# A change to a kernel

A Trainium2 kernel in raw Bass. Each change is traced through the code before it is run; then its result is given, and at the end why.

## The inputs

From the reference program:

~~~python
D_MODEL = 1024
BATCH = 1
SEQ = 1024
DEPTH = 1
BLOCK = 128
HEAD_DIM = 64
A_HEADS = 4
A_QK = 32
A_V = 2 * A_QK
B_QHEADS = 4
B_KVHEADS = 2
B_WINDOW = 128
C_PATTERNS = ((128, 1), (512, 4), (2048, 16))
C_HEADS = 4
D_HEADS = 4
D_TOPK_MAX = 256
IDX_HEADS = 8
IDX_DIM = 32
REL_BUCKETS = 32
REL_MAX_DIST = 2048
A_BIAS0 = 0
B_BIAS0 = A_BIAS0 + A_HEADS
C_BIAS0 = B_BIAS0 + B_QHEADS
D_BIAS0 = C_BIAS0 + len(C_PATTERNS) * C_HEADS
N_BIAS_HEADS = D_BIAS0 + D_HEADS
N_BRANCH = 4
BRANCH_WIDTH = 256
N_EXPERTS = 16
N_GROUPS = 4
EXPERTS_PER_GROUP = N_EXPERTS // N_GROUPS
TOP_K = 2
GROUP_SCORE_TOPK = 2
D_FF_EXPERT = 256
MOE_BLOCK = 128
DEEPNORM_ALPHA = (2 * DEPTH) ** 0.25
DEEPNORM_BETA = (8 * DEPTH) ** -0.25
IN_WIDTH = sum(w for _, w in IN_SPLITS)
kernel_name = 'hybrid_gated_four_mixer_deepnorm_moe'
_drawn_inputs = setup_inputs
def setup_inputs(seed: int = 0) -> dict:
    key = jax.random.key(seed)
    ks = jax.random.split(key, 21)
    L, D, E, F = DEPTH, D_MODEL, N_EXPERTS, D_FF_EXPERT
    def nrm(k, shape, s):
        return jax.random.normal(k, shape, jnp.float32) * s
    return {
        'x': nrm(ks[0], (BATCH, SEQ, D), 1.0),
        'c': nrm(ks[1], (BATCH, D), 1.0),
        'rel_table': nrm(ks[2], (REL_BUCKETS, N_BIAS_HEADS), 0.5),
        'w_router': nrm(ks[3], (D, E), D ** -0.5),
        'b_router': nrm(ks[4], (E,), 0.01),
        'w_ada': nrm(ks[5], (L, D, 6 * D), 0.1 * D ** -0.5),
        'b_ada': nrm(ks[6], (L, 6 * D), 0.01),
        'w_in': nrm(ks[7], (L, D, IN_WIDTH), D ** -0.5),
        'a_lambda_q': nrm(ks[8], (L, 2, A_QK), 0.1),
        'a_lambda_k': nrm(ks[9], (L, 2, A_QK), 0.1),
        'a_subln_g': 1.0 + nrm(ks[10], (L, A_V), 0.01),
        'b_sinks': nrm(ks[11], (L, B_QHEADS), 0.5),
        'w_branch': nrm(ks[12], (L, N_BRANCH, BRANCH_WIDTH, D), BRANCH_WIDTH ** -0.5),
        'w_out': nrm(ks[13], (L, D, D), DEEPNORM_BETA * D ** -0.5),
        'ln1_g': 1.0 + nrm(ks[14], (L, D), 0.01),
        'ln1_b': nrm(ks[15], (L, D), 0.01),
        'w_exp_gate': nrm(ks[16], (L, E, D, F), D ** -0.5),
        'w_exp_up': nrm(ks[17], (L, E, D, F), D ** -0.5),
        'w_exp_down': nrm(ks[18], (L, E, F, D), DEEPNORM_BETA * F ** -0.5),
        'ln2_g': 1.0 + nrm(ks[19], (L, D), 0.01),
        'ln2_b': nrm(ks[20], (L, D), 0.01),
    }
def setup_inputs(seed=0):
    import zlib
    import numpy as np
    out = dict(_drawn_inputs(seed))
    spreads = {}
    factors = {'a_subln_g': 7.229, 'b_sinks': 23.08, 'ln2_g': 32.247, 'ln2_b': 33.487}
    for name, (base, spread) in spreads.items():
        noise = np.random.default_rng([zlib.crc32(name.encode()), seed]).standard_normal(out[name].shape)
        drawn = base * np.exp(spread * noise) if base else spread * noise
        out[name] = __import__('jax').numpy.asarray(drawn.astype(out[name].dtype))
    for name, factor in factors.items():
        out[name] = (out[name] * factor).astype(out[name].dtype)
    return out
~~~

## The kernel

This version passes the check below. Parts that the changes do not touch are left out, as marked.

~~~python
import math
from contextlib import ExitStack
import numpy as np
import concourse.bass as bass
from concourse import mybir
F32 = mybir.dt.float32
ALU = mybir.AluOpType
ACT = mybir.ActivationFunctionType
AX = mybir.AxisListType
P = 128
D = 1024
S = 1024
KT = D // P
NT = S // P
HALF = 512
HD = 64
NE = 16
FF = 256
ALPHA = 2.0 ** 0.25
EPS = 1e-5
LAM0 = 0.8 - 0.6 * math.exp(0.0)
TOPK = 256
MASKED = -1.0e30
TAKEN = -3.0e38
LOWEST = -3.4e38
SPLITS = (("a_q", 256), ("a_k", 256), ("a_v", 256), ("b_q", 256), ("b_k", 128), ("b_v", 128),
          ("c_q", 768), ("c_k", 768), ("c_v", 768), ("d_q", 256), ("d_k", 64), ("d_v", 64),
          ("i_q", 256), ("i_k", 32), ("i_w", 8), ("gate", 4096))
COL = {}
for _n, _w in SPLITS:
    COL[_n] = sum(w for _, w in SPLITS[:len(COL)])
IN_WIDTH = sum(w for _, w in SPLITS)
TABLES = (("A", 0, 1024, 1023, 1, 1023), ("B", 4, 256, 255, 1, 127), ("C0", 8, 256, 255, 1, 128),
# ... lines 34 to 38 left out
TAB_W = _o
def table_constants():
    onehot = np.zeros((32, TAB_W), np.float32)
    mask = np.zeros((4, TAB_W), np.float32)
# ... lines 43 to 51 left out
    sel = np.zeros((4, 2, P), np.float32)
    for h in range(4):
        sel[h, h // 2, (h % 2) * 64:(h % 2) * 64 + 64] = 1.0
    blockones = np.zeros((P, P), np.float32)
    blockones[:64, :64] = blockones[64:, 64:] = 1.0 / 64
    tri = np.where(np.arange(P)[None, :] <= np.arange(P)[:, None], 0.0, MASKED).astype(np.float32)
    iota = np.broadcast_to(np.arange(16, dtype=np.float32) - 99.0, (P, 16)).copy()
    return dict(onehot=onehot, tabmask=mask, headsel=sel.reshape(4, 256), blockones=blockones,
                ident=np.eye(P, dtype=np.float32), causal=tri, iota=iota)
N_TAB = sum(-(-(x[2] + P) // HALF) for x in TABLES)
def build(nc, t, out, scratch):
    ctx = ExitStack()
    with ctx:
        def sb(name, shape, dt=F32):
            return ctx.enter_context(nc.sbuf_tensor(name, shape, dt))
        def sem(name):
            return ctx.enter_context(nc.semaphore(name))
        KB = 256
        uT_ = sb("uT", [P, KT, S])
        oT_ = sb("oT", [P, 4, 2, S])
        ring_ = sb("ring", [P, 2, KT * HALF])
        qkv_ = sb("qkv", [P, 32 * KB])
        strips_ = sb("strips", [P, 30 * KB])
        SR = sb("SR", [P, 4, S])
        PT = sb("PT", [P, 2, S])
        isel = sb("isel", [P, 4224])
        ident = sb("ident_sb", [P, P])
# ... lines 79 to 83 left out
        modT = sb("modT", [P, 48])
# ... lines 85 to 97 left out
        stats = sb("stats", [P, 2, 2, 6])
        mv = sb("mv", [P, 2, 2])
        sd = sb("sd", [P, 2])
        uT, oT = uT_, oT_
        ring = [ring_[:, i, :].rearrange("p (k n) -> p k n", k=KT) for i in range(2)]
        qT = qkv_[:, 0:2 * S].rearrange("p (a s) -> p a s", a=2)
        kT = qkv_[:, 2 * S:4 * S].rearrange("p (a s) -> p a s", a=2)
        V = qkv_[:, 4 * S:6 * S].rearrange("p (t n) -> p t n", t=NT)
# ... lines 106 to 109 left out
        yacc = xn
        x1 = oT_[:, :, :, :].rearrange("p a b s -> p (a b) s")
        vT = uT_
# ... lines 113 to 117 left out
        rows = strips_[:, 0:6 * S].rearrange("p (r s) -> p r s", r=6)
        pb = [ctx.enter_context(nc.psum_tensor(f"pb{i}", [P, HALF], F32)) for i in range(2)]
        psS = [ctx.enter_context(nc.psum_tensor(f"psS{i}", [P, S], F32)) for i in range(2)]
        psT = ctx.enter_context(nc.psum_tensor("psT", [P, S], F32))
        HSLOT = SR[:, 0:2, :].rearrange("p a (f s) -> p a f s", f=2)
        SIG = SR[:, 2:4, :].rearrange("p a (b s) -> p (a b) s", b=2)
        route = strips_[:, 6 * S:6 * S + 11 * P].rearrange("p (r t e) -> p r t e", r=11, t=NT)
        small = strips_[:, 6 * S + 11 * P:6 * S + 12 * P]
        pair = [(psT[:, 0:HALF], psT[:, HALF:S]), (pb[0][:], pb[1][:])]
# ... lines 127 to 160 left out
        y_ready, y_taken, x1_ready = sem("y_ready"), sem("y_taken"), sem("x1_ready")
        var_ready, sd_ready = sem("var_ready"), sem("sd_ready")
        logit_ready, logit_max, logit_exp, route_ready = (sem(n) for n in ("logit_ready", "logit_max", "logit_exp", "route_ready"))
        e_in, e_used = [sem("e_in0"), sem("e_in1")], sem("e_used")
        gu_ready, gu_taken, gsig_ready = sem("gu_ready"), sem("gu_taken"), sem("gsig_ready")
        h_ready, h_used = sem("h_ready"), sem("h_used")
        down_ready, down_taken = sem("down_ready"), sem("down_taken")
        fin_ready, out_done = sem("fin_ready"), sem("out_done")
        phase = sem("phase")
        dve_step, act_step = sem("dve_step"), sem("act_step")
        w = t["w_in"][0]
# ... lines 172 to 174 left out
        PROJ = {}
        def branch_chunks(name, q, k, v):
            PROJ[name] = len(chunks)
            chunks.append([(w, q, 256, 0)] + k)
            chunks.append([v])
# ... lines 180 to 187 left out
        ORDER = ("B", "C0", "C1", "C2", "A", "D")
        VCOLS = {"A": 256, "B": 128, "C0": 256, "C1": 256, "C2": 256, "D": 64}
        KCOLS = {"A": 2, "B": 2, "C0": 2, "C1": 2, "C2": 2, "D": 1}
        BASE = {"B": 0, "C0": 32, "C1": 64, "C2": 96, "A": 128, "D": 192}
        N_IDX = 8 * (NT - 2)
# ... lines 193 to 203 left out
        def pt_banks(k0, k1):
            return -(-(k1 - k0) // 4)
# ... lines 206 to 211 left out
        def bias_strip(name, h, n):
            if name in "AD":
                return stripAD[:, h, S - n:S]
            if name == "B":
                return stripB[:, h, 256 - n:256]
            g = int(name[1])
            return stripC[g][:, h, 256 - n:256] if g < 2 else stripC[g][:, h, 0:P]
        def idx_tile(j):
            at = sum((i + 1) * P for i in range(2, j))
            return isel[:, at:at + (j + 1) * P]
        def tile_tokens(ap, name, j):
            if name == "C1":
                return ap.rearrange("p (a r) -> p r a", r=4)[:, j // 2, (j % 2) * P:(j % 2) * P + P]
            if name == "C2":
                return ap.rearrange("p (a r) -> p r a", r=8)[:, j, :]
            return ap[:, j * P:(j + 1) * P]
        def half_in_order(dst, src, name, hf):
            if name in ("C1", "C2"):
                r = 4 if name == "C1" else 8
                n = HALF // r
                return (dst.rearrange("p (r a) -> p r a", r=r)[:, :, hf * n:(hf + 1) * n],
                        src.rearrange("p (a r) -> p r a", r=r))
            return dst[:, hf * HALF:(hf + 1) * HALF], src
        def rows_to_tokens(dst, src, name, hf):
            if name in ("C1", "C2"):
                r = 4 if name == "C1" else 8
                return (dst.rearrange("p (a r) -> p r a", r=r)[:, hf * r // 2:(hf + 1) * r // 2, :],
                        src.rearrange("p (r a) -> p r a", r=r // 2))
            return dst[:, hf * HALF:(hf + 1) * HALF], src
        RAW = {"A": 0, "B": 1, "C0": 2, "C1": 0, "C2": 3, "D": 3}
        def stand(eng, n):
            eng.drain().then_inc(phase, 1)
            eng.wait_ge(phase, 5 * n)
        onehot = SR[0:32, :, :].rearrange("p r s -> p (r s)")[:, 0:TAB_W]
        relt = PT[0:32, 0, 0:24]
        bcols = SR[:, 0:2, :].rearrange("p r (c n) -> p (r c n)", n=64)
        fac = [SR[0:4, g, :] for g in range(3)]
        fmax = SR[0:4, 3, :]
        fden = [PT[0:4, 0, :], PT[0:4, 1, :], bm[0:4, 0, :]]
        N_CONST = 15
        def down_w(e):
            return isel[:, (e % 2) * 2 * S:(e % 2 + 1) * 2 * S].rearrange("p (k n) -> p k n", k=2)
        OUTS = {"A": 16 + 6 + NT + 5 * (8 + NT + 32)}
        block = ctx.enter_context(nc.Block())
        @block.sync
        def _(sp):
            for a, b in ((ident[:], t["ident"]), (causal[:], t["causal"]), (bones[:], t["blockones"]),
# ... lines 259 to 267 left out
                         (sink[:], t["b_sinks"][0:1, :].broadcast_to([P, 4]))):
                sp.dma_start(a, b, allow_slow_non_contiguous=True).then_inc(const_in, 16)
            def chunk(n):
                if n >= 2:
                    sp.wait_ge(w_used, n - 1)
                for src, c0, wd, at in chunks[n]:
                    sp.dma_start(ring[n % 2][:, :, at:at + wd],
                                 src[:, c0:c0 + wd].rearrange("(k p) n -> p k n", p=P)).then_inc(w_landed[n % 2], 16)
            chunk(0)
            chunk(1)
# ... lines 278 to 286 left out
            def strip(dst, name, h, s):
                width = {x[0]: x[2] for x in TABLES}[name]
                c0 = TAB_OFF[name] + P - 1
                src = scratch["shifted"][h, 0:P * (TAB_W + P)].rearrange("(p n) -> p n", p=P)[:, c0:c0 + width]
                sp.dma_start(dst, src).then_inc(s, 16)
# ... lines 292 to 296 left out
            for n in range(2, PROJ["D"]):
                chunk(n)
                if n == 13:
                    sp.wait_ge(mod_ready, 1)
                    for r, c0 in ((0, 16), (1, 40)):
                        sp.dma_start(scratch["gates"][r].rearrange("(k p) -> p k", p=P), modT[:, c0:c0 + 8],
                                     allow_slow_non_contiguous=True).then_inc(gcols_out, 16)
            sp.wait_ge(a_biased, 1)
            for h in range(4):
# ... lines 306 to 310 left out
            for r, src in enumerate((scratch["gates"][0:1, :], t["ln1_g"], t["ln1_b"],
                                     scratch["gates"][1:2, :], t["ln2_g"], t["ln2_b"])):
                sp.dma_start(rows[:, r, :], src.broadcast_to([P, D])).then_inc(rows_in, 16)
            for d in range(KT):
                if d >= 2:
# ... lines 316 to 321 left out
                                 t["w_branch"][0, b, :, d * P:(d + 1) * P].rearrange("(k p) n -> p k n", p=P)
                                 ).then_inc(wb_in[d % 2], 16)
            stand(sp, 2)
            for hf in range(2):
                sp.dma_start(ring[hf], t["w_out"][0][:, hf * HALF:(hf + 1) * HALF]
                             .rearrange("(k p) n -> p k n", p=P)).then_inc(wo_in, 16)
            for j in range(NT):
                if j >= 2:
                    sp.wait_ge(x1_ready, j - 1)
                sp.dma_start(SR[:, j % 2, :], t["x"][0, j * P:(j + 1) * P, :]).then_inc(xr_in[j % 2], 16)
            stand(sp, 3)
            sp.dma_start(PT[:, 0, 0:P].rearrange("p (k e) -> p k e", k=KT),
                         t["w_router"].rearrange("(k p) e -> p k e", p=P)).then_inc(router_in, 16)
            sp.dma_start(PT[:, 0, P:P + NE], t["b_router"].rearrange("(a n) -> a n", a=1).broadcast_to([P, NE])
                         ).then_inc(router_in, 16)
            for e in range(NE):
                if e >= 2:
                    sp.wait_ge(e_used, e - 1)
                for at, name in ((0, "w_exp_gate"), (FF, "w_exp_up")):
                    sp.dma_start(ring[e % 2][:, :, at:at + FF],
                                 t[name][0, e].rearrange("(k p) n -> p k n", p=P)).then_inc(e_in[e % 2], 16)
                sp.dma_start(down_w(e), t["w_exp_down"][0, e].rearrange("(k p) n -> p k n", p=P)
                             ).then_inc(e_in[e % 2], 16)
            for j in range(NT):
                sp.wait_ge(fin_ready, j + 1)
                sp.dma_start(out[0, j * P:(j + 1) * P, :], yacc[:, j, :]).then_inc(out_done, 16)
            sp.wait_ge(out_done, 16 * NT)
        @block.tensor
        def _(pe):
            mm = nc.tensor.matmul
# ... lines 352 to 357 left out
            def landed(n):
                pe.wait_ge(w_landed[n % 2], 16 * sum(len(chunks[i]) for i in range(n % 2, n + 1, 2)))
            def bank():
                if n_out >= 2:
                    pe.wait_ge(out_taken, n_out - 1)
                return pb[n_out % 2]
            def norm_bank():
                if n_norm >= 2:
                    pe.wait_ge(norm_taken, n_norm - 1)
                return psT[:, (n_norm % 2) * HALF:(n_norm % 2 + 1) * HALF]
# ... lines 368 to 583 left out
                    last = mm(psT[:, j * NE:(j + 1) * NE], vT[:, k, j * P:(j + 1) * P],
                              PT[:, 0, k * NE:(k + 1) * NE], start=(k == 0), stop=(k == KT - 1))
            last.then_inc(logit_ready, 1)
            n = m = 0
            for e in range(NE):
                pe.wait_ge(e_in[e % 2], 48 * (e // 2 + 1))
                for hf in range(2):
                    for f in range(2):
                        if n >= 2:
                            pe.wait_ge(gu_taken, n - 1)
                        for g in range(2):
                            for k in range(KT):
                                last = mm(psS[n % 2][:, g * HALF:(g + 1) * HALF],
                                          ring[e % 2][:, k, g * FF + f * P:g * FF + (f + 1) * P],
                                          vT[:, k, hf * HALF:(hf + 1) * HALF], start=(k == 0), stop=(k == KT - 1))
                        last.then_inc(gu_ready, 1)
                        n += 1
                if e == 0:
                    pe.wait_ge(route_ready, 1)
                for hf in range(2):
                    pe.wait_ge(h_ready, 4 * e + 2 * hf + 2)
                    for j in range(4 * hf, 4 * hf + 4):
                        if m >= 2:
                            pe.wait_ge(down_taken, m - 1)
                        for c in range(2):
                            for f in range(2):
                                last = mm(pair[m % 2][c], HSLOT[:, hf, f, (j % 4) * P:(j % 4 + 1) * P],
                                          down_w(e)[:, f, c * HALF:(c + 1) * HALF], start=(f == 0), stop=(f == 1))
                        last.then_inc(down_ready, 1)
                        m += 1
                    pe.drain().then_inc(h_used, 1)
                pe.drain().then_inc(e_used, 1)
        @block.scalar
        def _(act):
            fn = nc.scalar.activation
            n_out = n_self = n_pt = n_vT = 0
            def take(dst, src, scale=1.0, bias=None):
                nonlocal n_out
                act.wait_ge(out_ready, n_out + 1)
                if bias is None:
                    ins = fn(dst, src, ACT.Copy, scale=scale)
                else:
                    ins = fn(dst, src, ACT.Identity, scale=scale, bias=bias)
                ins.then_inc(out_taken, 1)
                n_out += 1
            def nxt():
                return pb[n_out % 2]
            act.wait_ge(const_in, 16 * N_CONST)
            fn(cT[:, 1, :], cT[:, 0, :], ACT.Exp, scale=-1.0).then_inc(act_step, 1)
            act.wait_ge(lam_sum, 1)
            fn(lam[:, 0:2], psT[:, HALF:HALF + 2], ACT.Exp).then_inc(lam_exp, 1)
            act.wait_ge(mod_ready, 1)
            for k in range(KT):
                for hf in range(2):
# ... lines 638 to 682 left out
                def take_output(i):
                    h, j, k0, k1 = todo[i]
                    dst = tile_tokens(oT[:, RAW[name], h // 2, :], name, j)
                    take(dst[(h % 2) * 64:(h % 2) * 64 + 64], nxt()[0:64, 0:P])
# ... lines 687 to 712 left out
            def take_vT(j):
                nonlocal n_out
                for hf in range(2):
                    act.wait_ge(out_ready, n_out + 1)
                    for q in range(4):
                        k = 4 * hf + q
                        ins = fn(vT[:, k, j * P:(j + 1) * P], pb[n_out % 2][:, q * P:(q + 1) * P], ACT.Identity,
                                 scale=modT[:, 32 + k:33 + k], bias=modT[:, 24 + k:25 + k])
                    ins.then_inc(out_taken, 1)
                    n_out += 1
            for j in range(NT):
                act.wait_ge(var_ready, j + 1)
                fn(sd[:, 0:1], mv[:, 0, 1:2], ACT.Sqrt, bias=epsc[:]).then_inc(sd_ready, 1)
                if j >= 2:
                    take_vT(j - 2)
            take_vT(NT - 2)
            take_vT(NT - 1)
            stand(act, 3)
            act.wait_ge(logit_max, 1)
            fn(route[:, 0], route[:, 0], ACT.Exp).then_inc(logit_exp, 1)
            for n in range(4 * NE):
                act.wait_ge(gu_ready, n + 1)
                if n >= 2:
                    act.wait_ge(gu_taken, n - 1)
                fn(SIG[:, n % 2, :], psS[n % 2][:, 0:HALF], ACT.Sigmoid).then_inc(gsig_ready, 1)
            for j in range(NT):
                act.wait_ge(var_ready, NT + j + 1)
                fn(sd[:, 0:1], mv[:, 0, 1:2], ACT.Sqrt, bias=epsc[:]).then_inc(sd_ready, 1)
        @block.gpsimd
        def _(pool):
            pool.wait_ge(stripAD_in, 128)
            n = 0
            for j in range(2, NT):
                pool.wait_ge(sel_ready, j - 1)
                for h in range(4):
                    if n >= 2:
                        pool.wait_ge(biased, BASE["D"] + 8 + n - 1)
                    elif n == 0:
                        pool.wait_ge(norm_taken, 4 + 24 + 4)
                        pool.wait_ge(sum_done, 2)
                    wd = (j + 1) * P
                    nc.gpsimd.tensor_tensor(bm[:, n % 2, 0:wd], stripAD[:, h, S - wd:S], idx_tile(j), ALU.add
                                            ).then_inc(bm_ready, 1)
                    n += 1
            stand(pool, 1)
            stand(pool, 2)
            stand(pool, 3)
        @block.vector
        def _(dve):
            v = nc.vector
            n_self = 0
            def step(ins):
                nonlocal n_self
                n_self += 1
                ins.then_inc(dve_step, 1)
                dve.wait_ge(dve_step, n_self)
            v.memset(epsc[:], EPS)
            dve.wait_ge(const_in, 16 * N_CONST)
            v.memset(PT[0:32, 1, 0:P], 1.0)
            v.tensor_tensor(PT[0:32, 1, P:P + 2], lamq[:, 0, :], lamq[:, 1, :], ALU.mult).then_inc(lam_ops, 1)
            dve.wait_ge(act_step, 1)
            step(v.tensor_scalar(cT[:, 1, :], cT[:, 1, :], 1.0, None, ALU.add))
# ... lines 775 to 809 left out
            def top_k(j):
                acc = idx_tile(j)
                for _ in range(TOPK // 8):
                    step(v.max(top8[:], acc))
                    step(v.match_replace(acc, top8[:], acc, TAKEN))
                v.tensor_scalar(acc, acc, TAKEN, MASKED, ALU.not_equal, ALU.mult).then_inc(sel_ready, 1)
            n_norm = n_diff = 0
            def norm_src():
                nonlocal n_norm
                dve.wait_ge(norm_ready, n_norm + 1)
                n_norm += 1
                return psT[:, ((n_norm - 1) % 2) * HALF:((n_norm - 1) % 2 + 1) * HALF]
            TOPS = {"B": (2, 3), "C0": (4,), "C1": (5,), "C2": (6,), "A": (7,), "D": ()}
# ... lines 823 to 939 left out
            def layer_norm(dst, tmp, r, n):
                for hf in range(2):
                    ins = v.bn_stats(stats[:, 0, hf, :], tmp[:, hf * HALF:(hf + 1) * HALF])
                    step(ins)
                step(v.bn_aggr(mv[:, 0, :], stats[:, 0, :, :].rearrange("p a b -> p (a b)")))
                dve.sem_inc(var_ready, 1)
                dve.wait_ge(sd_ready, n + 1)
                step(v.reciprocal(sd[:, 1:2], sd[:, 0:1]))
                step(v.tensor_scalar(dst, tmp, mv[:, 0, 0:1], sd[:, 1:2], ALU.subtract, ALU.mult))
                step(v.tensor_tensor(dst, dst, rows[:, r, :], ALU.mult))
                return v.tensor_tensor(dst, dst, rows[:, r + 1, :], ALU.add)
# ... lines 951 to 963 left out
            R = [route[:, i] for i in range(11)]
# ... lines 965 to 977 left out
            for a in range(4):
                for b in range(a + 1, 4):
# ... lines 980 to 982 left out
                    first = False
            def first_best(mask, vals, n, tmp_):
                iot = iota[:, 0:n].unsqueeze(1).broadcast_to([P, NT, n])
                spread = c1.unsqueeze(2).broadcast_to([P, NT, n])
                step(v.tensor_reduce(c1, vals, AX.X, ALU.max))
                step(v.tensor_tensor(tmp_, vals, spread, ALU.is_equal))
                step(v.tensor_tensor(tmp_, tmp_, iot, ALU.mult))
                step(v.tensor_reduce(c1, tmp_, AX.X, ALU.min))
                step(v.tensor_tensor(mask, iot, spread, ALU.is_equal))
# ... lines 992 to 997 left out
            step(v.tensor_scalar(R[7], R[6], 2.0 * MASKED, None, ALU.mult))
            step(v.tensor_tensor(R[5], R[5], R[7], ALU.add))
            first_best(R[8], R[5], NE, R[4])
            step(v.tensor_tensor(R[6], R[6], R[8], ALU.add))
            step(v.tensor_tensor(R[6], R[6], R[0], ALU.mult))
            step(v.tensor_reduce(c1, R[6], AX.X, ALU.add))
            step(v.reciprocal(c1, c1))
            v.tensor_tensor(R[9], R[6], b3(c1), ALU.mult).then_inc(route_ready, 1)
            dve.wait_ge(route_ready, 1)
            m = 0
            def hidden(n):
                e, hf, f = n // 4, n // 2 % 2, n % 2
                dve.wait_ge(gsig_ready, n + 1)
                dve.wait_ge(gu_ready, n + 1)
                if e >= 1:
                    dve.wait_ge(h_used, 2 * (e - 1) + hf + 1)
                step(v.tensor_tensor(SIG[:, n % 2, :], psS[n % 2][:, 0:HALF], SIG[:, n % 2, :], ALU.mult))
                v.tensor_tensor(HSLOT[:, hf, f, :], psS[n % 2][:, HALF:S], SIG[:, n % 2, :], ALU.mult).then_inc(gu_taken, 1)
                dve.wait_ge(gu_taken, n + 1)
                dve.sem_inc(h_ready, 1)
            for e in range(NE):
                for n in range(4 * e, 4 * e + 4):
                    hidden(n)
                for j in range(NT):
                    dve.wait_ge(down_ready, m + 1)
                    for c in range(2):
                        y = yacc[:, j, c * HALF:(c + 1) * HALF]
                        if e == 0:
                            ins = v.tensor_scalar(y, pair[m % 2][c], R[9][:, j, e:e + 1], None, ALU.mult)
                        else:
                            ins = v.scalar_tensor_tensor(y, pair[m % 2][c], R[9][:, j, e:e + 1], y, ALU.mult, ALU.add)
                    ins.then_inc(down_taken, 1)
                    m += 1
            dve.wait_ge(down_taken, m)
            for j in range(NT):
                step(v.tensor_tensor(yacc[:, j, :], yacc[:, j, :], rows[:, 3, :], ALU.mult))
                step(v.scalar_tensor_tensor(tmp, x1[:, j, :], ALPHA, yacc[:, j, :], ALU.mult, ALU.add))
                layer_norm(yacc[:, j, :], tmp, 4, NT + j).then_inc(fin_ready, 1)
_INS = ['x', 'c', 'rel_table', 'w_router', 'b_router', 'w_ada', 'b_ada', 'w_in', 'a_lambda_q', 'a_lambda_k',
        'a_subln_g', 'b_sinks', 'w_branch', 'w_out', 'ln1_g', 'ln1_b', 'w_exp_gate', 'w_exp_up', 'w_exp_down',
        'ln2_g', 'ln2_b']
def kernel(**inputs):
# ... lines 1040 to 1044 left out
    t = {name: nc.dram_tensor(f"in_{name}", a.shape, mybir.dt.from_np(a.dtype), kind="ExternalInput").ap()
         for name, a in arrays.items()}
    out = nc.dram_tensor("out", (1, S, D), F32, kind="ExternalOutput").ap()
    scratch = {"gtab": nc.dram_tensor("gtab", (4, TAB_W), F32, kind="Internal").ap(),
               "shifted": nc.dram_tensor("shifted", (4, P * (TAB_W + P + 1)), F32, kind="Internal").ap(),
               "gates": nc.dram_tensor("gate_rows", (2, D), F32, kind="Internal").ap()}
    build(nc, t, out, scratch)
    r = run_bass_kernel_spmd(nc, [{f"in_{n}": a for n, a in arrays.items()}], core_ids=[0])
    return r.results[0]["out"]
~~~

## The check

Each version is built for the chip and then run in the instruction-level simulator with its race detector on. The run must end, and the outputs must be finite and agree with the reference within bounds. A version can fail by a data race, a semaphore race, a deadlock, NaN or inf, wrong values, a read of memory that it has not written, or a refusal by the build. The simulator fills memory that was never written with NaN and refuses most reads of bytes that still belong to an earlier tile. The race detector takes semaphore waits and drains, with what follows from them, as order. Queue order serves between TensorE's matmuls and transposes, except in the row-tile case below; on another engine it does not order a compute instruction's write after an earlier compute instruction's read, whatever the distance. It also counts as data races, when nothing orders them, two engines on one PSUM bank and 32-partition quadrant, reads included; two matmuls from different row tiles of one tiling mode into one bank and quadrant; and two Pool instructions in which different Q7 cores both read or both write the same 16 partitions, the cores being counted from each operand's start partition. A wait on an engine's compute instruction covers its earlier compute instructions. Most reads of SBUF or PSUM bytes last written under another tensor's name are refused, padding included.

## Change 1, to the kernel above

~~~diff
--- before.py
+++ after.py
@@ -16,6 +16,7 @@
 HD = 64
 NE = 16
 FF = 256
+NB = 2 * S // P + NE - 1
 ALPHA = 2.0 ** 0.25
 EPS = 1e-5
 LAM0 = 0.8 - 0.6 * math.exp(0.0)
@@ -56,7 +57,10 @@
     blockones[:64, :64] = blockones[64:, 64:] = 1.0 / 64
     tri = np.where(np.arange(P)[None, :] <= np.arange(P)[:, None], 0.0, MASKED).astype(np.float32)
     iota = np.broadcast_to(np.arange(16, dtype=np.float32) - 99.0, (P, 16)).copy()
-    return dict(onehot=onehot, tabmask=mask, headsel=sel.reshape(4, 256), blockones=blockones,
+    p = np.arange(P, dtype=np.float32)
+    return dict(before=(p[:, None] < p[None, :]).astype(np.float32), ones=np.ones((P, P), np.float32),
+                iota_row=np.broadcast_to(p, (P, P)).copy(),
+                token_id=(p[:, None] + P * np.arange(NT, dtype=np.float32)[None, :]), onehot=onehot, tabmask=mask, headsel=sel.reshape(4, 256), blockones=blockones,
                 ident=np.eye(P, dtype=np.float32), causal=tri, iota=iota)
 N_TAB = sum(-(-(x[2] + P) // HALF) for x in TABLES)
 def build(nc, t, out, scratch):
@@ -98,6 +102,10 @@
         stats = sb("stats", [P, 2, 2, 6])
         mv = sb("mv", [P, 2, 2])
         sd = sb("sd", [P, 2])
+        slot_idx = sb("slot_idx", [P, NB], mybir.dt.int32)
+        slot_now = sb("slot_now", [P, 2], mybir.dt.int32)
+        block_expert = sb("block_expert", [P, NB], mybir.dt.int32)
+        dest_idx = sb("dest_idx", [P, 2 * NT], mybir.dt.int32)
         uT, oT = uT_, oT_
         ring = [ring_[:, i, :].rearrange("p (k n) -> p k n", k=KT) for i in range(2)]
         qT = qkv_[:, 0:2 * S].rearrange("p (a s) -> p a s", a=2)
@@ -119,8 +127,12 @@
         pb = [ctx.enter_context(nc.psum_tensor(f"pb{i}", [P, HALF], F32)) for i in range(2)]
         psS = [ctx.enter_context(nc.psum_tensor(f"psS{i}", [P, S], F32)) for i in range(2)]
         psT = ctx.enter_context(nc.psum_tensor("psT", [P, S], F32))
-        HSLOT = SR[:, 0:2, :].rearrange("p a (f s) -> p a f s", f=2)
-        SIG = SR[:, 2:4, :].rearrange("p a (b s) -> p (a b) s", b=2)
+        XG, XT, YB = (qkv_[:, 2 * i * S:2 * (i + 1) * S].rearrange("p (r s) -> p r s", r=2) for i in range(3))
+        SIG, HN, HT = (qkv_[:, 6 * S + i * HALF:6 * S + (i + 1) * HALF].rearrange("p (r s) -> p r s", r=2) for i in range(3))
+        before, ones, iota_row = (SR[:, 3, i * P:(i + 1) * P] for i in range(3))
+        token_id = SR[:, 3, 3 * P:3 * P + NT]
+        onehots = SR[:, 0:2, :].rearrange("p r s -> p (r s)")
+        block_hot = SR[:, 2, 0:2 * NT * NB].rearrange("p (c b) -> p c b", b=NB)
         route = strips_[:, 6 * S:6 * S + 11 * P].rearrange("p (r t e) -> p r t e", r=11, t=NT)
         small = strips_[:, 6 * S + 11 * P:6 * S + 12 * P]
         pair = [(psT[:, 0:HALF], psT[:, HALF:S]), (pb[0][:], pb[1][:])]
@@ -161,11 +173,23 @@
         y_ready, y_taken, x1_ready = sem("y_ready"), sem("y_taken"), sem("x1_ready")
         var_ready, sd_ready = sem("var_ready"), sem("sd_ready")
         logit_ready, logit_max, logit_exp, route_ready = (sem(n) for n in ("logit_ready", "logit_max", "logit_exp", "route_ready"))
-        e_in, e_used = [sem("e_in0"), sem("e_in1")], sem("e_used")
-        gu_ready, gu_taken, gsig_ready = sem("gu_ready"), sem("gu_taken"), sem("gsig_ready")
-        h_ready, h_used = sem("h_ready"), sem("h_used")
-        down_ready, down_taken = sem("down_ready"), sem("down_taken")
-        fin_ready, out_done = sem("fin_ready"), sem("out_done")
+        moe_const_in = sem("moe_const_in")
+        counts_in, ranks = sem("counts_in"), sem("ranks")
+        hots_ready, slot_sum = sem("hots_ready"), sem("slot_sum")
+        slots_ready = sem("slots_ready")
+        e_in = [sem("e_in0"), sem("e_in1")]
+        xg_in = [sem("xg_in0"), sem("xg_in1")]
+        x1_out = sem("x1_out")
+        xt_ready, xt_taken = sem("xt_ready"), sem("xt_taken")
+        gu_ready, gsig_ready, h_ready = sem("gu_ready"), sem("gsig_ready"), sem("h_ready")
+        ht_ready, ht_taken = sem("ht_ready"), sem("ht_taken")
+        down_ready, yb_ready = sem("down_ready"), sem("yb_ready")
+        yb_out = [sem("yb_out0"), sem("yb_out1")]
+        pick_in = [sem(f"pick_in{i}") for i in range(4)]
+        y_added = sem("y_added")
+        fin_ready = sem("fin_ready")
+        out_done = [sem("out_done0"), sem("out_done1")]
+        silu_ready, pool_step, gather_go = sem("silu_ready"), sem("pool_step"), sem("gather_go")
         phase = sem("phase")
         dve_step, act_step = sem("dve_step"), sem("act_step")
         w = t["w_in"][0]
@@ -242,6 +266,14 @@
         def stand(eng, n):
             eng.drain().then_inc(phase, 1)
             eng.wait_ge(phase, 5 * n)
+        picks = qkv_[:, 0:4 * S].rearrange("p (r s) -> p r s", r=4)
+        ytmp = SR[:, 0:2, :]
+        yout = qkv_[:, 4 * S:6 * S].rearrange("p (r s) -> p r s", r=2)
+        picked = strips_[:, 6 * S + 7 * P:6 * S + 8 * P]
+        earlier = PT[:, 1, 0:(NT + 1) * NE]
+        topw, rank, blk, moved = (PT[:, 1, 2 * P + 2 * NT * i:2 * P + 2 * NT * (i + 1)] for i in range(4))
+        blk_sum = PT[:, 1, 3 * P:3 * P + NB]
+        blk_cmp = PT[:, 1, HALF:HALF + NB * NE].rearrange("p (b e) -> p b e", e=NE)
         onehot = SR[0:32, :, :].rearrange("p r s -> p (r s)")[:, 0:TAB_W]
         relt = PT[0:32, 0, 0:24]
         bcols = SR[:, 0:2, :].rearrange("p r (c n) -> p (r c n)", n=64)
@@ -249,8 +281,17 @@
         fmax = SR[0:4, 3, :]
         fden = [PT[0:4, 0, :], PT[0:4, 1, :], bm[0:4, 0, :]]
         N_CONST = 15
-        def down_w(e):
-            return isel[:, (e % 2) * 2 * S:(e % 2 + 1) * 2 * S].rearrange("p (k n) -> p k n", k=2)
+        def down_w(r):
+            return isel[:, r * 2 * S:(r + 1) * 2 * S].rearrange("p (k n) -> p k n", k=2)
+        def refill(b):
+            return not isinstance(b, int) or b >= 2
+        def blocks(eng, step_of):
+            step_of(0, 0, 0)
+            step_of(1, 1, 1)
+            with eng.Fori(1, NB // 2) as i:
+                step_of(i * 2, 0, 2)
+                step_of(i * 2 + 1, 1, 3)
+            step_of(NB - 1, 0, NB - 1)
         OUTS = {"A": 16 + 6 + NT + 5 * (8 + NT + 32)}
         block = ctx.enter_context(nc.Block())
         @block.sync
@@ -322,30 +363,40 @@
                                  t["w_branch"][0, b, :, d * P:(d + 1) * P].rearrange("(k p) n -> p k n", p=P)
                                  ).then_inc(wb_in[d % 2], 16)
             stand(sp, 2)
+            for dst, name in ((before, "before"), (ones, "ones"), (iota_row, "iota_row"), (token_id, "token_id")):
+                sp.dma_start(dst, t[name]).then_inc(moe_const_in, 16)
             for hf in range(2):
                 sp.dma_start(ring[hf], t["w_out"][0][:, hf * HALF:(hf + 1) * HALF]
                              .rearrange("(k p) n -> p k n", p=P)).then_inc(wo_in, 16)
             for j in range(NT):
                 if j >= 2:
                     sp.wait_ge(x1_ready, j - 1)
+                    sp.dma_start(scratch["x1"][(j - 2) * P:(j - 1) * P, :], x1[:, j - 2, :]).then_inc(x1_out, 16)
                 sp.dma_start(SR[:, j % 2, :], t["x"][0, j * P:(j + 1) * P, :]).then_inc(xr_in[j % 2], 16)
+            for j in (NT - 2, NT - 1):
+                sp.wait_ge(x1_ready, j + 1)
+                sp.dma_start(scratch["x1"][j * P:(j + 1) * P, :], x1[:, j, :]).then_inc(x1_out, 16)
             stand(sp, 3)
             sp.dma_start(PT[:, 0, 0:P].rearrange("p (k e) -> p k e", k=KT),
                          t["w_router"].rearrange("(k p) e -> p k e", p=P)).then_inc(router_in, 16)
             sp.dma_start(PT[:, 0, P:P + NE], t["b_router"].rearrange("(a n) -> a n", a=1).broadcast_to([P, NE])
                          ).then_inc(router_in, 16)
-            for e in range(NE):
-                if e >= 2:
-                    sp.wait_ge(e_used, e - 1)
+            sp.wait_ge(slots_ready, 1)
+            def load_weights(b, r, least):
+                if refill(b):
+                    sp.wait_ge(down_ready, b - 1)
+                e = sp.value_load(block_expert[0:1, bass.ds(b, 1)], min_val=0, max_val=NE - 1)
                 for at, name in ((0, "w_exp_gate"), (FF, "w_exp_up")):
-                    sp.dma_start(ring[e % 2][:, :, at:at + FF],
-                                 t[name][0, e].rearrange("(k p) n -> p k n", p=P)).then_inc(e_in[e % 2], 16)
-                sp.dma_start(down_w(e), t["w_exp_down"][0, e].rearrange("(k p) n -> p k n", p=P)
-                             ).then_inc(e_in[e % 2], 16)
+                    sp.dma_start(ring[r][:, :, at:at + FF],
+                                 t[name][0, bass.ds(e, 1), :, :].rearrange("e (k p) n -> p (e k) n", p=P)).then_inc(e_in[r], 16)
+                sp.dma_start(down_w(r), t["w_exp_down"][0, bass.ds(e, 1), :, :].rearrange("e (k p) n -> p (e k) n", p=P)
+                             ).then_inc(e_in[r], 16)
+            blocks(sp, load_weights)
             for j in range(NT):
                 sp.wait_ge(fin_ready, j + 1)
-                sp.dma_start(out[0, j * P:(j + 1) * P, :], yacc[:, j, :]).then_inc(out_done, 16)
-            sp.wait_ge(out_done, 16 * NT)
+                sp.dma_start(out[0, j * P:(j + 1) * P, :], yout[:, j % 2, :]).then_inc(out_done[j % 2], 16)
+            for o in out_done:
+                sp.wait_ge(o, 16 * NT // 2)
         @block.tensor
         def _(pe):
             mm = nc.tensor.matmul
@@ -584,35 +635,56 @@
                     last = mm(psT[:, j * NE:(j + 1) * NE], vT[:, k, j * P:(j + 1) * P],
                               PT[:, 0, k * NE:(k + 1) * NE], start=(k == 0), stop=(k == KT - 1))
             last.then_inc(logit_ready, 1)
-            n = m = 0
-            for e in range(NE):
-                pe.wait_ge(e_in[e % 2], 48 * (e // 2 + 1))
-                for hf in range(2):
+            pe.wait_ge(moe_const_in, 64)
+            pe.wait_ge(counts_in, 1)
+            mm(pb[0][:, 0:P], before, picked, start=True, stop=False)
+            mm(pb[0][:, 0:P], ones, earlier[:, 0:P], start=False, stop=True)
+            mm(pb[0][:, P:P + NE], ones, earlier[:, P:P + NE], start=True, stop=True).then_inc(ranks, 1)
+            pe.wait_ge(hots_ready, 1)
+            for c in range(2 * NT):
+                last = mm(pb[1][:, 0:NB], onehots[:, c * P:(c + 1) * P], block_hot[:, c, :],
+                          start=(c == 0), stop=(c == 2 * NT - 1))
+            last.then_inc(slot_sum, 1)
+            pe.wait_ge(slots_ready, 1)
+            def rows_T(b, r, least):
+                pe.wait_ge(xg_in[r], (b // 2 + 1) * 16 if isinstance(b, int) else b * 8 + (16 - 8 * r))
+                if refill(b + 1):
+                    pe.wait_ge(xt_taken, b)
+                for k in range(KT):
+                    last = nc.tensor.transpose(psT[:, k * P:(k + 1) * P], XG[:, r, k * P:(k + 1) * P], ident[:])
+                last.then_inc(xt_ready, 1)
+            def gate_up(b, r, least):
+                pe.wait_ge(e_in[r], (b // 2 + 1) * 48 if isinstance(b, int) else b * 24 + (48 - 24 * r))
+                pe.wait_ge(xt_taken, b + 1)
+                if refill(b):
+                    pe.wait_ge(ht_taken, b - 1)
+                for k in range(KT):
+                    last = mm(pb[r][:], XT[:, r, k * P:(k + 1) * P], ring[r][:, k, :], start=(k == 0), stop=(k == KT - 1))
+                last.then_inc(gu_ready, 1)
+            def hidden_T(b, r):
+                pe.wait_ge(h_ready, b + 1)
+                for f in range(2):
+                    last = nc.tensor.transpose(pb[r][:, f * P:(f + 1) * P], HN[:, r, f * P:(f + 1) * P], ident[:])
+                last.then_inc(ht_ready, 1)
+            def down(b, r, least):
+                pe.wait_ge(ht_taken, b + 1)
+                if refill(b):
+                    pe.wait_ge(yb_ready, b - 1)
+                for c in range(2):
                     for f in range(2):
-                        if n >= 2:
-                            pe.wait_ge(gu_taken, n - 1)
-                        for g in range(2):
-                            for k in range(KT):
-                                last = mm(psS[n % 2][:, g * HALF:(g + 1) * HALF],
-                                          ring[e % 2][:, k, g * FF + f * P:g * FF + (f + 1) * P],
-                                          vT[:, k, hf * HALF:(hf + 1) * HALF], start=(k == 0), stop=(k == KT - 1))
-                        last.then_inc(gu_ready, 1)
-                        n += 1
-                if e == 0:
-                    pe.wait_ge(route_ready, 1)
-                for hf in range(2):
-                    pe.wait_ge(h_ready, 4 * e + 2 * hf + 2)
-                    for j in range(4 * hf, 4 * hf + 4):
-                        if m >= 2:
-                            pe.wait_ge(down_taken, m - 1)
-                        for c in range(2):
-                            for f in range(2):
-                                last = mm(pair[m % 2][c], HSLOT[:, hf, f, (j % 4) * P:(j % 4 + 1) * P],
-                                          down_w(e)[:, f, c * HALF:(c + 1) * HALF], start=(f == 0), stop=(f == 1))
-                        last.then_inc(down_ready, 1)
-                        m += 1
-                    pe.drain().then_inc(h_used, 1)
-                pe.drain().then_inc(e_used, 1)
+                        last = mm(psS[r][:, c * HALF:(c + 1) * HALF], HT[:, r, f * P:(f + 1) * P],
+                                  down_w(r)[:, f, c * HALF:(c + 1) * HALF], start=(f == 0), stop=(f == 1))
+                last.then_inc(down_ready, 1)
+            def pe_block(b, r, least):
+                if least < NB - 1:
+                    rows_T(b + 1, 1 - r, least + 1)
+                gate_up(b, r, least)
+                if least >= 1:
+                    down(b - 1, 1 - r, least - 1)
+                hidden_T(b, r)
+            rows_T(0, 0, 0)
+            blocks(pe, pe_block)
+            down(NB - 1, 0, NB - 1)
         @block.scalar
         def _(act):
             fn = nc.scalar.activation
@@ -730,11 +802,34 @@
             stand(act, 3)
             act.wait_ge(logit_max, 1)
             fn(route[:, 0], route[:, 0], ACT.Exp).then_inc(logit_exp, 1)
-            for n in range(4 * NE):
-                act.wait_ge(gu_ready, n + 1)
-                if n >= 2:
-                    act.wait_ge(gu_taken, n - 1)
-                fn(SIG[:, n % 2, :], psS[n % 2][:, 0:HALF], ACT.Sigmoid).then_inc(gsig_ready, 1)
+            def take_rows(b, r, least):
+                act.wait_ge(xt_ready, b + 1)
+                if refill(b):
+                    act.wait_ge(gu_ready, b - 1)
+                for k in range(KT):
+                    ins = fn(XT[:, r, k * P:(k + 1) * P], psT[:, k * P:(k + 1) * P], ACT.Identity,
+                             scale=modT[:, 32 + k:33 + k], bias=modT[:, 24 + k:25 + k])
+                ins.then_inc(xt_taken, 1)
+            def store_results(b, r):
+                act.wait_ge(yb_ready, b + 1)
+                act.dma_start(scratch["yb"][bass.ds(b * P, P), :] if not isinstance(b, int) else
+                              scratch["yb"][b * P:(b + 1) * P, :], YB[:, r, :]).then_inc(yb_out[r], 16)
+            def act_block(b, r, least):
+                if least < NB - 1:
+                    take_rows(b + 1, 1 - r, least + 1)
+                act.wait_ge(gu_ready, b + 1)
+                if refill(b):
+                    act.wait_ge(h_ready, b - 1)
+                fn(SIG[:, r, :], pb[r][:, 0:FF], ACT.Sigmoid).then_inc(gsig_ready, 1)
+                act.wait_ge(ht_ready, b + 1)
+                if refill(b):
+                    act.wait_ge(down_ready, b - 1)
+                fn(HT[:, r, :], pb[r][:, 0:FF], ACT.Copy).then_inc(ht_taken, 1)
+                if least >= 1:
+                    store_results(b - 1, 1 - r)
+            take_rows(0, 0, 0)
+            blocks(act, act_block)
+            store_results(NB - 1, 0)
             for j in range(NT):
                 act.wait_ge(var_ready, NT + j + 1)
                 fn(sd[:, 0:1], mv[:, 0, 1:2], ACT.Sqrt, bias=epsc[:]).then_inc(sd_ready, 1)
@@ -757,6 +852,28 @@
             stand(pool, 1)
             stand(pool, 2)
             stand(pool, 3)
+            pool.wait_ge(x1_out, 16 * NT)
+            pool.wait_ge(slots_ready, 1)
+            def gather_rows(b, r, least):
+                if refill(b):
+                    pool.wait_ge(xt_ready, b - 1)
+                idx = slot_idx[:, b:b + 1] if isinstance(b, int) else slot_idx[:, bass.ds(b, 1)]
+                nc.gpsimd.tensor_copy(slot_now[:, r:r + 1], idx).then_inc(pool_step, 1)
+                pool.wait_ge(pool_step, b + 1)
+                pool.sem_inc(gather_go, 1)
+                nc.gpsimd.indirect_dma_start(XG[:, r, :], None, scratch["x1"],
+                                             bass.IndirectOffsetOnAxis(ap=slot_now[:, r:r + 1], axis=0)
+                                             ).then_inc(xg_in[r], 16)
+            blocks(pool, gather_rows)
+            pool.wait_ge(yb_out[0], 16 * (NB // 2 + 1))
+            pool.wait_ge(yb_out[1], 16 * (NB // 2))
+            for c in range(2 * NT):
+                j, m = c // 2, c % 2
+                if c >= 4:
+                    pool.wait_ge(y_added, c // 2 - 1)
+                nc.gpsimd.indirect_dma_start(picks[:, c % 4, :], None, scratch["yb"],
+                                             bass.IndirectOffsetOnAxis(ap=dest_idx[:, 8 * m + j:8 * m + j + 1], axis=0)
+                                             ).then_inc(pick_in[c % 4], 16)
         @block.vector
         def _(dve):
             v = nc.vector
@@ -998,41 +1115,89 @@
             step(v.tensor_scalar(R[7], R[6], 2.0 * MASKED, None, ALU.mult))
             step(v.tensor_tensor(R[5], R[5], R[7], ALU.add))
             first_best(R[8], R[5], NE, R[4])
-            step(v.tensor_tensor(R[6], R[6], R[8], ALU.add))
-            step(v.tensor_tensor(R[6], R[6], R[0], ALU.mult))
-            step(v.tensor_reduce(c1, R[6], AX.X, ALU.add))
+            for m, mask in ((0, R[6]), (1, R[8])):
+                step(v.tensor_tensor(R[4], mask, R[0], ALU.mult))
+                step(v.tensor_reduce(topw[:, 8 * m:8 * m + 8], R[4], AX.X, ALU.add))
+            step(v.tensor_tensor(c1, topw[:, 0:8], topw[:, 8:16], ALU.add))
             step(v.reciprocal(c1, c1))
-            v.tensor_tensor(R[9], R[6], b3(c1), ALU.mult).then_inc(route_ready, 1)
-            dve.wait_ge(route_ready, 1)
-            m = 0
-            def hidden(n):
-                e, hf, f = n // 4, n // 2 % 2, n % 2
-                dve.wait_ge(gsig_ready, n + 1)
-                dve.wait_ge(gu_ready, n + 1)
-                if e >= 1:
-                    dve.wait_ge(h_used, 2 * (e - 1) + hf + 1)
-                step(v.tensor_tensor(SIG[:, n % 2, :], psS[n % 2][:, 0:HALF], SIG[:, n % 2, :], ALU.mult))
-                v.tensor_tensor(HSLOT[:, hf, f, :], psS[n % 2][:, HALF:S], SIG[:, n % 2, :], ALU.mult).then_inc(gu_taken, 1)
-                dve.wait_ge(gu_taken, n + 1)
-                dve.sem_inc(h_ready, 1)
-            for e in range(NE):
-                for n in range(4 * e, 4 * e + 4):
-                    hidden(n)
-                for j in range(NT):
-                    dve.wait_ge(down_ready, m + 1)
-                    for c in range(2):
-                        y = yacc[:, j, c * HALF:(c + 1) * HALF]
-                        if e == 0:
-                            ins = v.tensor_scalar(y, pair[m % 2][c], R[9][:, j, e:e + 1], None, ALU.mult)
-                        else:
-                            ins = v.scalar_tensor_tensor(y, pair[m % 2][c], R[9][:, j, e:e + 1], y, ALU.mult, ALU.add)
-                    ins.then_inc(down_taken, 1)
-                    m += 1
-            dve.wait_ge(down_taken, m)
+            for m in range(2):
+                step(v.tensor_tensor(topw[:, 8 * m:8 * m + 8], topw[:, 8 * m:8 * m + 8], c1, ALU.mult))
+            step(v.tensor_tensor(R[7], R[6], R[8], ALU.add))
+            step(v.memset(earlier[:, 0:NE], 0.0))
             for j in range(NT):
-                step(v.tensor_tensor(yacc[:, j, :], yacc[:, j, :], rows[:, 3, :], ALU.mult))
-                step(v.scalar_tensor_tensor(tmp, x1[:, j, :], ALPHA, yacc[:, j, :], ALU.mult, ALU.add))
-                layer_norm(yacc[:, j, :], tmp, 4, NT + j).then_inc(fin_ready, 1)
+                ins = v.tensor_tensor(earlier[:, (j + 1) * NE:(j + 2) * NE], earlier[:, j * NE:(j + 1) * NE],
+                                      R[7][:, j, :], ALU.add)
+                if j < NT - 1:
+                    step(ins)
+            ins.then_inc(counts_in, 1)
+            dve.wait_ge(moe_const_in, 64)
+            dve.wait_ge(ranks, 1)
+            step(v.tensor_copy(R[1], pb[0][:, 0:P].rearrange("p (t e) -> p t e", t=NT)))
+            cnt, nblk, bend, tmp16 = (small[:, 16 * i:16 * i + 16] for i in range(1, 5))
+            step(v.tensor_copy(cnt, pb[0][:, P:P + NE]))
+            step(v.tensor_scalar(nblk, cnt, 0.0, None, ALU.is_gt))
+            for m in range(1, NT):
+                step(v.scalar_tensor_tensor(nblk, cnt, float(m * P), nblk, ALU.is_gt, ALU.add))
+            src, dst = nblk, bend
+            step(v.tensor_copy(bend, nblk))
+            for sh in (1, 2, 4, 8):
+                step(v.tensor_copy(tmp16, bend))
+                step(v.tensor_tensor(bend[:, sh:NE], tmp16[:, sh:NE], tmp16[:, 0:NE - sh], ALU.add))
+            step(v.tensor_tensor(blk_cmp, bend.unsqueeze(1).broadcast_to([P, NB, NE]),
+                                 iota_row[:, 0:NB].unsqueeze(2).broadcast_to([P, NB, NE]), ALU.is_le))
+            step(v.tensor_reduce(blk_sum, blk_cmp, AX.X, ALU.add))
+            step(v.tensor_scalar(blk_sum, blk_sum, float(NE - 1), None, ALU.min))
+            step(v.tensor_copy(block_expert[:], blk_sum))
+            step(v.tensor_tensor(tmp16, bend, nblk, ALU.subtract))
+            for m, mask in ((0, R[6]), (1, R[8])):
+                step(v.tensor_tensor(R[4], mask, R[1], ALU.mult))
+                step(v.tensor_reduce(rank[:, 8 * m:8 * m + 8], R[4], AX.X, ALU.add))
+                step(v.tensor_tensor(R[4], mask, tmp16.unsqueeze(1).broadcast_to([P, NT, NE]), ALU.mult))
+                step(v.tensor_reduce(blk[:, 8 * m:8 * m + 8], R[4], AX.X, ALU.add))
+            step(v.tensor_scalar(moved, rank, float(P), None, ALU.is_ge))
+            for m in range(2, NT):
+                step(v.scalar_tensor_tensor(moved, rank, float(m * P), moved, ALU.is_ge, ALU.add))
+            step(v.scalar_tensor_tensor(rank, moved, -float(P), rank, ALU.mult, ALU.add))
+            step(v.tensor_tensor(blk, blk, moved, ALU.add))
+            step(v.scalar_tensor_tensor(moved, blk, float(P), rank, ALU.mult, ALU.add))
+            step(v.tensor_copy(dest_idx[:], moved))
+            for c in range(2 * NT):
+                j = c % NT
+                v.tensor_scalar(onehots[:, c * P:(c + 1) * P], iota_row, rank[:, c:c + 1], None, ALU.is_equal)
+                ins = v.tensor_scalar(block_hot[:, c, :], iota_row[:, 0:NB], blk[:, c:c + 1], token_id[:, j:j + 1],
+                                      ALU.is_equal, ALU.mult)
+            ins.then_inc(hots_ready, 1)
+            dve.wait_ge(slot_sum, 1)
+            v.tensor_copy(slot_idx[:], pb[1][:, 0:NB]).then_inc(slots_ready, 1)
+            def results(b, r, least):
+                dve.wait_ge(down_ready, b + 1)
+                if refill(b):
+                    dve.wait_ge(yb_out[r], b // 2 * 16 if isinstance(b, int) else b * 8 - 8 * r)
+                v.tensor_copy(YB[:, r, :], psS[r][:]).then_inc(yb_ready, 1)
+            def dve_block(b, r, least):
+                dve.wait_ge(gsig_ready, b + 1)
+                v.tensor_tensor(SIG[:, r, :], pb[r][:, 0:FF], SIG[:, r, :], ALU.mult).then_inc(silu_ready, 1)
+                dve.wait_ge(silu_ready, b + 1)
+                if refill(b):
+                    dve.wait_ge(ht_ready, b - 1)
+                v.tensor_tensor(HN[:, r, :], pb[r][:, FF:2 * FF], SIG[:, r, :], ALU.mult).then_inc(h_ready, 1)
+                if least >= 1:
+                    results(b - 1, 1 - r, least - 1)
+            blocks(dve, dve_block)
+            results(NB - 1, 0, NB - 1)
+            for j in range(NT):
+                q = (2 * j) % 4
+                y = ytmp[:, j % 2, :]
+                dve.wait_ge(pick_in[q], 16 * (j // 2 + 1))
+                step(v.tensor_scalar(y, picks[:, q, :], topw[:, j:j + 1], None, ALU.mult))
+                dve.wait_ge(pick_in[q + 1], 16 * (j // 2 + 1))
+                v.scalar_tensor_tensor(y, picks[:, q + 1, :], topw[:, 8 + j:9 + j], y, ALU.mult, ALU.add).then_inc(y_added, 1)
+                dve.wait_ge(y_added, j + 1)
+                step(v.tensor_tensor(y, y, rows[:, 3, :], ALU.mult))
+                step(v.scalar_tensor_tensor(y, x1[:, j, :], ALPHA, y, ALU.mult, ALU.add))
+                if j >= 2:
+                    dve.wait_ge(out_done[j % 2], 16 * (j // 2))
+                layer_norm(yout[:, j % 2, :], y, 4, NT + j).then_inc(fin_ready, 1)
 _INS = ['x', 'c', 'rel_table', 'w_router', 'b_router', 'w_ada', 'b_ada', 'w_in', 'a_lambda_q', 'a_lambda_k',
         'a_subln_g', 'b_sinks', 'w_branch', 'w_out', 'ln1_g', 'ln1_b', 'w_exp_gate', 'w_exp_up', 'w_exp_down',
         'ln2_g', 'ln2_b']
@@ -1047,6 +1212,8 @@
     out = nc.dram_tensor("out", (1, S, D), F32, kind="ExternalOutput").ap()
     scratch = {"gtab": nc.dram_tensor("gtab", (4, TAB_W), F32, kind="Internal").ap(),
                "shifted": nc.dram_tensor("shifted", (4, P * (TAB_W + P + 1)), F32, kind="Internal").ap(),
+               "x1": nc.dram_tensor("x1_rows", (S, D), F32, kind="Internal").ap(),
+               "yb": nc.dram_tensor("block_results", (NB * P, D), F32, kind="Internal").ap(),
                "gates": nc.dram_tensor("gate_rows", (2, D), F32, kind="Internal").ap()}
     build(nc, t, out, scratch)
     r = run_bass_kernel_spmd(nc, [{f"in_{n}": a for n, a in arrays.items()}], core_ids=[0])
~~~

### Trace

1. Hunks in order.
- `NB = 2*1024//128 + 15 = 31`. New constants before, ones, iota_row, token_id.
- New SBUF int32 tensors slot_idx, slot_now, block_expert, dest_idx.
- XG, XT, YB, SIG, HN, HT are laid in `qkv_`; constants, `onehots` and `block_hot` in `SR`; picks, yout, ytmp, PT views.
- New semaphores; `blocks` peels 0, 1, runs `Fori(1, 15)`, then block 30.
- SP: constant loads after `stand(sp, 2)`, x1 stores, weights by expert register.
- PE: rank matmuls in pb[0], slot sum in pb[1], block pipeline in psT, pb, psS.
- ACT: XT from psT, sigmoid, HT, stores of YB. Pool: gathers. DVE: slot calculation, block body, final norm.

2. Space. `qkv_` has 32*256 = 8192 floats. XG, XT, YB take 6*1024 = 6144; SIG, HN, HT take 3*512, to 7680. It fits. `block_hot` needs 16*31 = 496 ≤ 1024. PT row 1: earlier 0..144, topw 256..272, rank 272, blk 288, moved 304..320, blk_sum 384..415, blk_cmp 512..1008. These are disjoint. New tensors add 4*(31+2+31+16) = 320 bytes a partition; the total cannot be formed.

3. Does the SP constant load into `SR[:, 3, :]` meet older use? It follows `stand(sp, 2)`, in which all five engines drain; SR rows 0 and 1 then hold x tiles. Row 3 as `tmp` is possible, since `tmp` is defined in left-out lines (the old `layer_norm(..., tmp, ...)`). HSLOT and SIG used all of SR after phase 3, and the old final loop used `tmp` beside SR. Its place is not printed; no guess is made.

4. Do x1 stores follow their writes? `sp.wait_ge(x1_ready, j - 1)` at j=2 waits 1, then tile 0 is stored. The tail waits 7 and 8. `x1_out` totals 8*16 = 128, and Pool waits `16 * NT` = 128. SP's x1_out has one waiter, at the full count, so shared increments are fine. What x1_ready follows in DVE is left out; the old reuse of SR row j%2 rested on it, and its name says x1 is written. Does DVE rewrite x1 later? The end only reads it.

5. The XG gather takes rows of x1, and take_rows applies modT scale and bias per k after transpose, as `take_vT` did from its transposed source. That source in left-out PE lines is presumably x1; it matches the names.

6. Ranks. pb[0][:, 0:P] is a group of two matmuls, start then stop. Then `mm(pb[0][:, P:P+NE], ..., start=True)` clears bits in the bank after the first group is complete, so nothing is lost. `before[p, q]` = 1 for p<q, so out[q] counts earlier tokens in the tile; ones with earlier gives prior tiles. `picked` is strips_ at 6S+7P, i.e. R[7], and R[7] = R[6]+R[8]. `earlier[:, 0:128]` is the 8 prefixes, 128:144 the total.
DVE's loop: for j=7 no step, but `counts_in` covers the write. PT row 1 was last used by others before phase 3, closed by the stand. PT row 0 holds the router.
Is pb[0] free? take_vT's reads end before `stand(act, 3)`.

7. Does R[6] still hold the first mask? `first_best(R[8], R[5], NE, R[4])` leaves it; the old code added R[8] to R[6]. R[7] was R[6]*2*MASKED, used for R[5]; now overwritten. R[0] holds exp over its sum. `step(v.tensor_tensor(R[4], mask, R[0], ...))`: fine. `c1` is a [P, NT] view in left-out lines; b3(c1) and `first_best` confirm it. Where is c1 in `small`? cnt etc. begin at small[16]; c1 at small[0:8] is likely but hidden. c1 is dead after topw anyway.

8. Blocks per expert: nblk = 1 if cnt>0, plus one for each m*128 exceeded, m to 7. The maximum count is 1024: 8 blocks. Prefix sum by shifts with tmp16 copies is right. Total blocks ≤ 31. block_expert[b] counts bend ≤ b, min 15. `v.tensor_scalar(blk_sum, blk_sum, 15, None, ALU.min)` is the form used elsewhere. Conversion to int32 of whole floats is exact. tmp16 = bend - nblk is the start.
rank to 1023; moved = count of m*128 ≤ rank for m=1..7. dest = blk*128 + rank mod 128. Index layout c = 8m+j: topw, rank and dest_idx[8m+j] all agree.

9. slot_idx: out[s, b] = sum over tokens of onehots[t, s]*block_hot[t, b], with token_id already multiplied into block_hot. Stationary onehots[:, c] is [128 tokens, 128 slots], moving [128, 31]. Ids up to 1023 in fp32 matmul are exact if fp32 is. Empty slots give 0, a valid row. `ins` at hots_ready covers the earlier onehots writes on the engine. onehots in SR rows 0,1: x tiles are read before phase 3. block_hot is in row 2, before in row 3. Is `tmp` needed there? layer_norm now uses `y`. Fine.

10. value_load by SP of block_expert after `slots_ready` 1, which covers earlier DVE writes. For PE, `wait_ge(slots_ready, 1)` covers slot_idx's read of pb[1] and, as DVE is earlier, pb[0]. Row register `b` in Fori: `b - 1` waits by expression. ACT has no wait on slots_ready but waits xt_ready.

11. rows_T count: b=1, r=1: (0+1)*16 = 16. Loop b=2,r=0: 2*8+16 = 32; int formula (1+1)*16 = 32. b=3,r=1: 24+8 = 32 correct. But pe_block calls rows_T(b+1, 1-r): at b=2: b+1=3,r=1: 32. At b=3: 4,r=0: 48 correct. b=30 integer is reached from register b=29: 30*8+16 = 256 = 16*16 correct. e_in: b=2: 48+48 = 96; b=3: 72+24 = 96 correct. YB: results(b-1, 1-r) with b=3: block 2, r=0: 2*8 = 16 correct; block 3, r=1: 24-8 = 16 correct. When b=2 in loop, results(1, r=1): argument is register expression i*2-1, so refill is true though the block is 1: wait 8-8 = 0, satisfied trivially. Likewise down(b-1) with b=2 gives yb_ready ≥ 0: trivial. All good. Can a wait with value 0 be met by anything? It is trivially true.

12. psT hand-over: `if refill(b + 1)` with argument b waits `xt_taken ≥ b`. Argument 0: refill(1) false. Argument 1: refill(2): xt_taken ≥ 1, take_rows(0) done. Good. The first use of psT: logits read by DVE before ranks; PE waits slots_ready. Good.

13. pb[r] use: gate_up(b) writes pb[r], waits ht_taken ≥ b-1, i.e. block b-2's HT read done; DVE's reads of pb[r] for block b-2 precede h_ready, hence hidden_T. hidden_T(b) overwrites pb[r] after h_ready ≥ b+1: DVE finished reading up; ACT's sigmoid read precedes gsig. Block 0: pb[0] last read before slots_ready. Block 1 with pb[1]: slot_idx's read. ACT's sigmoid and DVE are ordered by gsig_ready. DVE reads two different ways, one engine. Good.
psS[r]: down(b) waits yb_ready ≥ b-1. The first two: psS earlier use ended before the stand. Good.

14. XT: take_rows(b) writes XT[r], waits gu_ready ≥ b-1, gate_up(b-2) done. XG: Pool waits xt_ready ≥ b-1: transposes of b-2 done. slot_now[r] overwritten while the gather of b-2 reads indices? xg_in[r] reached implies xt_ready. Good. pool_step wait b+1. `gather_go` is incremented and never waited.
ring[r], down_w: SP waits down_ready ≥ b-1, covering block b-2. In the first two blocks: ring was w_out, before phase 3; isel before. Good. SIG: ACT waits h_ready ≥ b-1: block b-2's DVE read done. HN: DVE waits ht_ready. HT: down_ready ≥ b-1. Same-engine DVE write SIG then read is guarded by silu_ready.
The first-use regions of `qkv_`: what yacc/xn alias is hidden (xn may be in `qkv_` at 0:8S); x normed ended by phase 3. `rows` is in strips_. Good.

15. Deadlock test at block 0. PE: rows_T(0), rows_T(1) needs xt_taken 1; ACT take_rows(0), then take_rows(1) at act_block(0). gate_up(0), hidden_T waits h_ready 1; ACT sigmoid, DVE h_ready; ACT waits ht_ready 1, copies. Block 1: PE rows_T(2) waits xt_taken 2, xg_in[0] 32: Pool waits xt_ready 1. gate_up(1), down(0), then hidden_T(1). ACT block 1: take_rows(2) needs gu_ready 1; sigmoid; HT; store(0) waits yb_ready 1, DVE results(0) after h_ready 2. Block 2: SP waits down_ready 1; PE gate_up(2) fine. No cycle.

16. Last part. Pool waits yb_out[0] 16*16, yb_out[1] 16*15: 16 even and 15 odd blocks. Picks overlay XG and XT (rows 0..3 at 0:4S). All consumed, since stores follow. Does DMA-to-DVE order chain hold? yes via yb_out. yout overlays YB at 4S:6S; YB's DMA reads must end before DVE writes; DVE waits pick_in, Pool issued it after yb_out. Good. pick c: slot c%4; wait y_added ≥ c//2-1: c=4 needs 1, token tile 0 done. DVE waits 16*(j//2+1). Good: c=2j+m, q=2j%4.
y_added covers the earlier scalar read of pick q as well. ytmp in SR rows 0,1: onehots read by PE before slot_sum; good. DVE reuses y at j+2: same-engine WAR, with layer_norm's steps waiting after each read; the last read of y is the `tensor_scalar(dst, tmp...)`, stepped.
layer_norm's last instruction writes fin_ready without a DVE wait; yout reused at j+2 after out_done. sd and mv: var_ready is sem_inc after a step; mv reads by ACT precede sd_ready. `sd_ready, n+1` with n=NT+j matches.

17. SP final: fin_ready j+1, out_done split by parity, 16*4 each. DVE waits 16*(j//2): j=2: 16. Good. ACT's `var_ready` loop after store_results.

18. Operands. fp32 transposes write fp32 PSUM. `block_hot` with two pointer scalars fp32. Pool copies int32 in SBUF. Indirect DMAs are issued from Pool, one index per partition. `onehots` pointer-scalar compare is legal. The fp32 DMA of dynamic weights is plain on SP. Semaphore count per core: about 15 more names than before; the total is hidden but moderate. In-loop semaphore values stay below 48*16 = 768.
Do gate_up's swapped operands suit? Stationary XT [128 d, 128 slots], moving ring [128, 512]: out [slots, gate|up]. h = up * gate*sigmoid. Good.

19. DVE write hazards not stepped: onehots loop, disjoint writes. `slot_idx` read by Pool after slots_ready; dest_idx earlier. The `earlier` memset in PT row 1: lam_ops used it long before. Race on `before/ones` with SR row 3: writers in phase 2 to 3 if `tmp` lies there; the load runs beside layer_norm 1. Old `tmp` had to survive beside HSLOT and SIG across no moment, so SR[:, 2 or 3] is possible; hidden lines. The author's choosing row 3 and block_hot in row 2 suggests `tmp` is row 2, as x takes rows 0 and 1.

20. The forecast is a pass. The riskiest access is the load into SR row 3 beside the first norm, resting on unseen lines; next are the register waits, closed by `b * 8 + (16 - 8 * r)`. No printed line yields a fault.

Verdict before the run: it passes the check (chance of passing: 75 in 100).

### Result

The version passed the check.

## Why change 1 passed

A near version failed with a data race:

~~~text
RaceCondition: Single-core race (core 0)
WRITE(qkv) without proper synchronization with prior op READ(qkv) that updates yb_out1 to 16, but this WRITE only waited on yb_out1 >= 0. The prior op is SDMA packets on HWDGE queue of Activation (qActDynamicHW) engines 0,1,2,3,4,5,6,7,8,9,10,11,12,13,14,15 (#1 on engine 0).
[cut]
~~~

From that version to this one (the hunks that bear on the fault; 8 others are left out):

~~~diff
--- before.py
+++ after.py
@@ -284,4 +284,6 @@
         def down_w(r):
             return isel[:, r * 2 * S:(r + 1) * 2 * S].rearrange("p (k n) -> p k n", k=2)
+        def refill(b):
+            return not isinstance(b, int) or b >= 2
         def blocks(eng, step_of):
             step_of(0, 0, 0)
@@ -1170,5 +1172,5 @@
             def results(b, r, least):
                 dve.wait_ge(down_ready, b + 1)
-                if least >= 2:
+                if refill(b):
                     dve.wait_ge(yb_out[r], b // 2 * 16 if isinstance(b, int) else b * 8 - 8 * r)
                 v.tensor_copy(YB[:, r, :], psS[r][:]).then_inc(yb_ready, 1)
~~~

The likeliest break is reuse of `YB[:, 1, :]` inside the `Fori` body. `results` for an odd block is called with `least - 1`, that is 1, on every trip, although only the first trip's block is 1. Here `refill(b)` is true for a register block number, so the wait is `b * 8 - 8 * r`: 0 for block 1, 16 for block 3. Block 1's store out of `YB[:, 1, :]` raises `yb_out[1]` to 16, so block 3's copy starts after it.

The near version tested `least >= 2`. With 1 passed, the wait was not emitted for odd blocks 3 to 27. Its message fits: a `WRITE(qkv)` that "only waited on yb_out1 >= 0" against the store that "updates yb_out1 to 16"; likely block 3's `tensor_copy` against block 1's store.

If `down` tested `least` too (its earlier line is not printed), it lost its `yb_ready` wait in the same way, but `ht_taken` covered it: ACT raises it for block 3 only after `store_results` of block 1 has waited on `yb_ready`. That chain orders the store's issue, not its completion. The deciding rule is in the DMA skill page: only the full 16 means that all data has landed. The message names the missing wait for it.

On a chip. No chip run of this version is shown, and a pass in the simulator leaves that open.

The trace in hindsight. The forecast was right. Step 11 decided it: `refill` is true for the register argument, and "block 3, r=1: 24-8 = 16" is correct. False steps: 3, "HSLOT and SIG used all of SR after phase 3": `SIG[:, n % 2, :]` reaches only SR row 2, so neither touched row 3. 14, "xg_in[r] reached implies xt_ready", is reversed: `rows_T` waits on `xg_in` before raising `xt_ready`. 18, "about 15 more names": 33 semaphores replace 12, so 21 more. 20 names `b * 8 + (16 - 8 * r)`, which is the gather's wait; the line guarding YB is `b * 8 - 8 * r`. Steps 3, 4, 5, 7, 14 and 19 rest on left-out lines or guesses (`tmp`, `x1_ready`, `vT`'s source, `c1`, `xn`). The pass settles, for the simulator, the doubt over the load into SR row 3.

To carry over. When a pipelined body is peeled and then looped, check that a refill wait is decided by every trip the emitted code serves, not by the first trip's constant, especially for calls made one block behind; ordering after a store's issue does not order after its completion.
